# A change to a kernel

A Trainium2 kernel in raw Bass. Each change is traced through the code before it is run; then its result is given, and at the end why.

## The inputs

From the reference program:

~~~python
D_MODEL = 1024
BATCH = 1
SEQ = 256
DEPTH = 2
GDN_HEADS = D_MODEL // 256
GDN_DK = 128
GDN_DV = 128
GDN_CONV = 4
GDN_CHUNK = 64
MOBA_HEADS = D_MODEL // 128
MOBA_DH = 64
MOBA_BLOCK = 256
MOBA_TOPK = 3
MOBA_QCHUNK = 32
ROPE_DIMS = MOBA_DH // 4
ROPE_THETA = 500000.0
GDN_QK_W = GDN_HEADS * GDN_DK
GDN_V_W = GDN_HEADS * GDN_DV
MOBA_W = MOBA_HEADS * MOBA_DH
D_MIX = GDN_V_W + MOBA_W
IN_SPLITS = (GDN_QK_W, GDN_QK_W, GDN_V_W, GDN_HEADS, GDN_HEADS, GDN_V_W, MOBA_W, MOBA_W, MOBA_W)
N_IN = sum(IN_SPLITS)
D_FF = 256 * ((8 * D_MODEL // 3 + 255) // 256)
FFN_CONV = 3
DEEPNORM_ALPHA = (2 * DEPTH) ** 0.25
DEEPNORM_BETA = (8 * DEPTH) ** -0.25
LN_EPS = 1e-5
NORM_EPS = 1e-6
GRID_W = 64
CTX_LEN = 256
N_MIXERS = 2
RET_HEADS = 4
RET_QK_DIM = D_MODEL // RET_HEADS
RET_V_DIM = 2 * D_MODEL // RET_HEADS
RET_CHUNK = 128
NAT_HEAD_DIM = 32
NAT_HEADS = D_MODEL // NAT_HEAD_DIM
NAT_WIN_ROWS = 8
NAT_WIN_COLS = 16
MLP_HIDDEN = 4 * D_MODEL
ROPE_BASE = 10000.0
def setup_inputs(seed=0):
    out = dict(first_inputs(seed))
    for name, value in second_inputs(seed + 1).items():
        if name != "x":
            out[name + "_2"] = value
    return out
def setup_inputs(seed=0):
    import zlib
    import numpy as np
    out = dict(_drawn_inputs(seed))
    spreads = {}
    factors = {'gdn_norm_g': 8.0, 'ffn_conv_b': 8.0, 'ada_b_2': 3.209, 'nat_rpb_2': 64.0}
    for name, (base, spread) in spreads.items():
        noise = np.random.default_rng([zlib.crc32(name.encode()), seed]).standard_normal(out[name].shape)
        drawn = base * np.exp(spread * noise) if base else spread * noise
        out[name] = jnp.asarray(drawn.astype(out[name].dtype))
    for name, factor in factors.items():
        out[name] = (out[name] * factor).astype(out[name].dtype)
    return out
~~~

## The kernel

This version passes the check below. Parts that the changes do not touch are left out, as marked.

~~~python
from contextlib import ExitStack, contextmanager
import concourse.bass as bass
from concourse import mybir
F32 = mybir.dt.float32
F32R = mybir.dt.float32r
ALU = mybir.AluOpType
ACT = mybir.ActivationFunctionType
AX_X = mybir.AxisListType.X
P = 128
D = 1024
KT = D // P
SEQ = 256
NT = SEQ // P
# ... lines 14 to 16 left out
HG, CHUNK = 4, 64
N_CHUNKS = SEQ // CHUNK
HM, DH = 8, 64
D_FF = 2816
FT = D_FF // P
COL_A, COL_Z, COL_QB = 1536, 1544, 2056
# ... lines 23 to 25 left out
GRID_W = 64
RAW_SLOTS, SPLIT_SLOTS, UNIT = 4, 2, 2048
# ... lines 28 to 35 left out
C_MISC = C_NAT + GRID_W
C_FOLD = C_MISC + 2
C_REV = C_FOLD + 24
C_SEL = C_REV + P
C_END = C_SEL + 39
# ... lines 41 to 128 left out
class Lane:
    def __init__(self, name, eng):
        self.name, self.eng = name, eng
        self.made, self.used, self.loop, self.unit = {}, {}, None, 0
    def _value(self, kind, counts, sem):
# ... lines 134 to 137 left out
        step = per.get(f"{kind} {sem}", 0)
        return counts[sem] + i * step if step else counts[sem]
    def gives(self, sem, by=1):
        self.made[sem] = self.made.get(sem, 0) + by
        return by
    def takes(self, sem, by=1):
        self.used[sem] = self.used.get(sem, 0) + by
        return self._value("used", self.used, sem)
    def beyond(self, sem, ahead):
        return self._value("used", self.used, sem) + ahead
# ... lines 148 to 150 left out
    def turns(self, key, n):
# ... lines 152 to 154 left out
        before = {f"{kind} {sem}": v for kind, counts in kinds for sem, v in counts.items()}
# ... lines 156 to 160 left out
        for kind, counts in kinds:
            for sem, v in counts.items():
                if v != before.get(f"{kind} {sem}", 0):
                    found[f"{kind} {sem}"] = v - before.get(f"{kind} {sem}", 0)
                    counts[sem] += (n - 1) * found[f"{kind} {sem}"]
        assert found == per, (key, found)
def build(nc, a, out):
    with ExitStack() as ctx:
        held = {}
        def on(name):
            if name not in held:
                held[name] = ctx.enter_context(nc.semaphore(name))
            return held[name]
        def tensors(scope):
            return lambda name, shape, dt=F32: scope.enter_context(nc.sbuf_tensor(name, [P] + shape, dt))
        sb = tensors(ctx)
        cst = sb("cst", [C_END])
        raw = sb("raw", [RAW_SLOTS, UNIT])
        w_hi = sb("w_hi", [SPLIT_SLOTS, UNIT], F32R)
        w_lo = sb("w_lo", [SPLIT_SLOTS, UNIT], F32R)
        xs = sb("xs", [NT, D])
        rows = sb("rows", [3, P])
        par = sb("par", [3, P])
        rows2 = sb("rows2", [2, P])
        par2 = sb("par2", [2, P])
# ... lines 186 to 191 stand in the diff
        cs = sb1("cs", [KT, 54])
        sb1("edge1", [8])
        xt_hi = sb1("xt_hi", [KT, SEQ], F32R)
        xt_lo = sb1("xt_lo", [KT, SEQ], F32R)
# ... lines 196 to 199 left out
        v_beta = sa("v_beta", [NT, 512])
        k_bg = sa("k_bg", [NT, 512])
        k_dec = sa("k_dec", [NT, 512])
        kn = sa("kn", [HG, SEQ])
        dec_y = sa("dec_y", [NT, 512])
        d_inc = sa("d_inc", [NT, 512])
        d_beta = sa("d_beta", [NT, 512])
        a_mat = sa("a_mat", [NT, 512])
        attn = sa("attn", [NT, 512])
        att2 = sa("att2", [2, NT, 512])
        x_inv = sa("x_inv", [NT, 512])
# ... lines 211 to 216 left out
        qk_t = sa("qk_t", [2 * HM // 2, SEQ])
        pm = sa("pm", [2, 384])
        pm_t = sa("pm_t", [2, 384])
        rot = pm_t[:, :, :].rearrange("p b c -> p (b c)")[:, 0:512].rearrange("p (i t h c) -> p i t h c", i=4, t=NT,
# ... lines 221 to 226 stand in the diff
        squares = att2[:, :, :, :].rearrange("p a t n -> p (a t n)").rearrange("p (f c) -> p f c", f=8)
        m_lev = [attn[:, :, 0:HG * CHUNK], attn[:, :, HG * CHUNK:2 * HG * CHUNK]]
        pa.close()
        pb = ExitStack()
        sbb = tensors(pb)
        h_hi = sbb("h_hi", [FT, SEQ], F32R)
        h_lo = sbb("h_lo", [FT, SEQ], F32R)
# ... lines 234 to 293 left out
        ps = [ctx.enter_context(nc.psum_tensor(f"ps{i}", [P, 512], F32)) for i in range(8)]
        V, A, G, T = nc.vector, nc.scalar, nc.gpsimd, nc.tensor
        ident = cst[:, C_ID:C_ID + P]
        ones = cst[:, C_ONE:C_ONE + P]
# ... lines 298 to 302 left out
            return ap.unsqueeze(1).to_broadcast([P, n, ap.shape[1]])
        def fetch(sp, halves):
            s = sp.unit % RAW_SLOTS
            sp.unit += 1
            sp.eng.wait_ge(on("w_split"), sp.takes("w_split"))
# ... lines 308 to 328 stand in the diff
            v = w.rearrange("(k p) n -> p k n", p=P)
            return [v[:, :, bass.ds(c, P)] for c in (c0, c1)]
        def rows_unit(w, k0, c0, n_k=4, width=512):
            v = w.rearrange("(k p) n -> p k n", p=P)
            h = n_k // 2
            return [v[:, bass.ds(k0 + h * j, h), bass.ds(c0, width)] for j in range(2)]
        def split_hi(act):
            s, t = act.unit % RAW_SLOTS, act.unit % SPLIT_SLOTS
            act.unit += 1
# ... lines 338 to 341 left out
            for h in range(2):
                w = slice(h * UNIT // 2, (h + 1) * UNIT // 2)
                nc.scalar.activation(w_hi[:, t, w], raw[:, s, w], ACT.Copy).then_inc(on("w_hi"), act.gives("w_hi"))
        def split_lo_half(dve, h):
            s, t = dve.unit % RAW_SLOTS, dve.unit % SPLIT_SLOTS
            dve.unit += h
# ... lines 348 to 350 left out
        def split_lo(dve):
            split_lo_half(dve, 0)
            split_lo_half(dve, 1).then_inc(on("w_split"), dve.gives("w_split"))
        def unit_slot(pe):
            t = pe.unit % SPLIT_SLOTS
            pe.unit += 1
            pe.eng.wait_ge(on("w_split"), pe.takes("w_split"))
# ... lines 358 to 366 left out
        def release(pe, bank=7):
            t = (pe.unit - 1) % SPLIT_SLOTS
            T.matmul(ps[bank][:, 508:510], w_hi[:, t, 0:P], w_hi[:, t, 0:2], start=True, stop=True).then_inc(
# ... lines 370 to 381 left out
        def up_unit_early(pe, outs, x_hi, x_lo, sem, behind_norm):
# ... lines 383 to 387 left out
            pe.eng.wait_ge(on("w_hi"), 2 * (both - RAW_SLOTS) - 1)
# ... lines 389 to 398 left out
            else:
                pe.eng.wait_ge(on("w_split"), both)
            for k in range(KT):
                T.matmul(outs[0], w_lo[:, t, k * P:(k + 1) * P], x_hi[:, k, :], start=False, stop=k == KT - 1)
            pe.eng.wait_ge(on("w_split"), both)
# ... lines 404 to 423 left out
        def out_held(pe):
            held = {}
            for t in range(NT):
                x = slice(t * P, (t + 1) * P)
                for c in range(2):
# ... lines 429 to 437 left out
                    last.then_inc(on("y_ps"), pe.gives("y_ps"))
        def down_by_tile(pe):
            pe.eng.wait_ge(on("h"), pe.takes("h", 2))
            hi, lo = unit_slot(pe)
            for t in range(NT):
# ... lines 443 to 450 left out
                last.then_inc(on("y_ps"), pe.gives("y_ps"))
        def down_held(pe):
            held = {}
            for t in range(NT):
                x = slice(t * P, (t + 1) * P)
                for n in range(2):
# ... lines 457 to 460 left out
                    for j in range(2):
                        f = FT - 4 + 2 * n + j
                        for c in range(2):
                            w = slice(j * D + c * 512, j * D + (c + 1) * 512)
                            first, last = three(ps[2 * c + t][:, :], h_hi[:, f, x], h_lo[:, f, x], hi[:, w], lo[:, w],
                                                False, n == j == 1)
                            if j == c == 0 and t == n:
                                begun(pe, first)
# ... lines 469 to 496 stand in the diff
        UNIT_BANK = (0, 4, 5)
        def mixer_steps():
            head = ["gram", ("mt", 0), "vt", ("mt", 1), "turn", ("mt", 2), ("mt", 3)]
            attention = {("y", 1): ("ma", 0), ("y", 2): ("mb", 0), ("x", 2): ("mc", 0),
                         ("y", 3): ("ma", 1), ("y", 4): ("mb", 1), ("x", 4): ("mc", 1),
                         ("y", 5): ("ma", 2), "uw": ("mb", 2), ("ws", 0): ("mc", 2),
                         ("ov", 0): ("ma", 3), ("ws", 1): ("mb", 3), ("ov", 1): ("mc", 3)}
            rule = [(part, n) for n in range(1, 6) for part in "yx"] + ["uw"]
            for n in range(N_CHUNKS):
                early = [[], [], ["oa"], ["oc"]][n]
                rule += [("ws", n)] + [(part, 0) for part in early] + [("ov", n)]
                if n == 2:
                    rule += [("ob", 0)]
            rule += [("out", 0), ("oa", 1), ("ob", 1), ("oc", 1), ("out", 1)]
            order = head
            for step in rule:
                order += [step] + ([attention[step]] if step in attention else [])
            return order
        def hs(h):
            return slice(h * P, (h + 1) * P)
# ... lines 517 to 520 left out
        def pe_start(pe):
            pe.eng.wait_ge(on("warm"), pe.takes("warm"))
            pe_warm(3)
            pe.eng.wait_ge(on("ident_in"), pe.takes("ident_in", 16))
            for t in range(NT):
                pe.eng.wait_ge(on(f"x_in{t}"), pe.takes(f"x_in{t}", 16))
                for k in range(KT):
                    ins = T.transpose(ps[2 * t + k // 4][:, hs(k % 4)], xs[:, t, k * P:(k + 1) * P], ident)
                ins.then_inc(on("xnt_ps"), pe.gives("xnt_ps"))
            pe_warm(4)
        def pe_warm(n):
            for _ in range(n):
                T.matmul(ps[6][:, :], a_mat[:, 0, 0:P], a_mat[:, 0, :], start=True, stop=True)
        def pe_params(pe):
            pe.eng.wait_ge(on("rows_in"), pe.takes("rows_in", 16 * 8))
            for n in range(3):
                ins = T.transpose(ps[6][:, hs(n)], rows[:, n, :], ident)
            ins.then_inc(on("par_ps"), pe.gives("par_ps"))
        def pe_params2(pe):
            pe.eng.wait_ge(on("rows2_in"), pe.takes("rows2_in", 80))
            for n in range(2):
                ins = T.transpose(ps[7][:, hs(n)], rows2[:, n, :], ident)
            ins.then_inc(on("par2_ps"), pe.gives("par2_ps"))
        def pe_mixer(pe, l):
            for u in range(6):
# ... lines 546 to 554 left out
                if u == 0:
                    up_unit_early(pe, outs, xt_hi, xt_lo, "qkv_ps", l > 0)
                else:
                    up_unit(pe, outs, xt_hi, xt_lo, "qkv_ps")
                if u == 0:
# ... lines 560 to 565 stand in the diff
                if n == 1:
                    pe.eng.wait_ge(on("conv"), pe.takes("conv", 3))
# ... lines 568 to 573 stand in the diff
                        pe_step(pe, "kn")
                if n == 2:
                    pe.eng.wait_ge(on("tok_out"), pe.takes("tok_out", 4))
                if n < 3:
                    pe_step(pe, EARLY[n])
                if n == 2:
                    pe.eng.wait_ge(on("tok_out"), pe.takes("tok_out", 2))
# ... lines 581 to 594 stand in the diff
            pe.eng.wait_ge(on("mix_rule"), pe.takes("mix_rule", 2))
            out_held(pe)
            release(pe, 0)
        def pe_sums_end(pe):
            pe.eng.wait_ge(on("sums_row"), pe.takes("sums_row"))
            for t in range(NT):
                ins = T.matmul(ps[7][:, 320 + 16 * t:336 + 16 * t], sums_row[:, t * P:(t + 1) * P],
                               cst[:, C_FOLD:C_FOLD + 16], start=True, stop=True)
            ins.then_inc(on("ss_ps"), pe.gives("ss_ps"))
        def pe_step(pe, step):
            name, n = step if isinstance(step, tuple) else (step, 0)
            if name == "ss":
                pe.eng.wait_ge(on("lay_in"), pe.takes("lay_in", 64))
                pe.eng.wait_ge(on("sq"), pe.takes("sq", 4))
                for x in (xt_hi, xt_lo):
                    for k in range(KT):
                        T.matmul(ps[7][32 * (k % 4):32 * (k % 4) + 32, 64:64 + SEQ], ab[:, k, :], x[:, k, :].bitcast(F32),
                                 start=x is xt_hi and k < 4, stop=False)
                for f in range(8):
                    ins = T.matmul(ps[7][32 * (f % 4):32 * (f % 4) + 32, 64:64 + SEQ],
                                   cst[:, C_SEL + 7 - f:C_SEL + 39 - f], squares[:, f, :], start=False, stop=f >= 4)
                ins.then_inc(on("sums_ps"), pe.gives("sums_ps"))
            elif name == "gsum":
# ... lines 618 to 623 left out
                for t in range(NT):
                    T.matmul(ps[t][:, :], cst[:, C_BD:C_BD + P], dec_y[:, t, :], start=True, stop=True).then_inc(
# ... lines 626 to 646 left out
            elif name == "gram":
                for t in range(NT):
                    pe.eng.wait_ge(on("kn"), pe.takes("kn"))
# ... lines 650 to 656 left out
            elif name == "y":
                for t in range(NT):
                    pe.eng.wait_ge(on("x_inv"), pe.takes("x_inv"))
# ... lines 660 to 683 left out
            elif name == "uw":
                pe.eng.wait_ge(on("k_bg"), pe.takes("k_bg", 2))
# ... lines 686 to 700 left out
            elif name == "ws":
                t, half, other = n // 2, half_of(n % 2), half_of(1 - n % 2)
# ... lines 703 to 707 left out
                for h in range(HG):
                    ws = T.matmul(ps[4][other, hs(h)], w_t[:, h, tok], state[:, hs(h)], start=True, stop=True)
                    os_ = T.matmul(ps[t][half, hs(h)], qkv[:, h, tok], state[:, hs(h)], start=True, stop=True)
                ws.then_inc(on("ws_ps"), pe.gives("ws_ps"))
                os_.then_inc(on("os_ps"), pe.gives("os_ps"))
            elif name == "ov":
                t, lo = n // 2, CHUNK * (n % 2)
                half = slice(lo, lo + CHUNK)
# ... lines 716 to 769 left out
        def pe_norm(pe, src, bank=4, fold=False):
# ... lines 771 to 784 left out
        def pe_ffn(pe, l):
# ... lines 786 to 793 left out
            for j in range(FT // 2 - (2 if l + 1 < DEPTH else 1)):
# ... lines 795 to 809 left out
            else:
                down_by_tile(pe)
            if l + 1 == DEPTH:
                pe.eng.wait_ge(on("c_hi"), pe.takes("c_hi", NT))
            release(pe)
# ... lines 815 to 825 stand in the diff
            fetch_ada(sp, l, range(ADA_FIRST, ADA_UNITS))
            for c in range(2):
                after_ada(sp, l, c + 1)
                fetch(sp, rows_unit(w_out, 0, 512 * c))
# ... lines 830 to 832 left out
            with sp.turns("up", (FT - 2) // 4) as i:
# ... lines 834 to 836 left out
            for j in range(FT // 2):
                fetch(sp, rows_unit(w_down, 2 * j, 0, n_k=2, width=D))
        def pool_start(pool):
            G.memset(rows[:, :, :], 0.0).then_inc(on("p_step"), pool.gives("p_step"))
            G.memset(rows2[:, :, :], 0.0).then_inc(on("p_step"), pool.gives("p_step"))
            G.memset(cs[:, :, :], 0.0).then_inc(on("cs_zero"), pool.gives("cs_zero"))
# ... lines 843 to 857 left out
        def pool_params(pool, l):
# ... lines 859 to 863 left out
            def load(dst, src, sem="rows_in"):
                e.dma_start(dst, src).then_inc(on(sem), pool.gives(sem, 16))
# ... lines 866 to 885 left out
        def pool_mixer(pool, l):
# ... lines 887 to 889 left out
            for step in [*EARLY, *mixer_steps()]:
# ... lines 891 to 893 left out
                if name == "ss":
                    pool.eng.wait_ge(on("pow_in"), pool.takes("pow_in"))
                    G.tensor_tensor(gp[:, 64:80], gp[:, 64:80],
                                             cst[:, C_MISC:C_MISC + 1].to_broadcast([P, 16]), ALU.pow).then_inc(
                                                 on("pow_out"), pool.gives("pow_out"))
                elif name == "turn":
                    pool.eng.wait_ge(on("x_inv"), pool.takes("x_inv", NT))
# ... lines 901 to 903 left out
                    for t in range(NT):
# ... lines 905 to 907 left out
                        ins.then_inc(on("k_bg"), pool.gives("k_bg"))
# ... lines 909 to 912 left out
                elif name == "ob":
                    pool.eng.wait_ge(on("pow_in"), pool.takes("pow_in"))
                    at = 176 + 4 * n
                    G.tensor_tensor(gp[:, at:at + 4], gp[:, at:at + 4],
                                             cst[:, C_MISC:C_MISC + 1].to_broadcast([P, 4]), ALU.pow).then_inc(
# ... lines 918 to 922 left out
        def pool_norm(pool):
            for t in range(NT):
# ... lines 925 to 929 left out
                G.tensor_tensor(small[:, c:c + 1], small[:, c:c + 1],
                                         cst[:, C_MISC:C_MISC + 1], ALU.pow).then_inc(
                                             on("pow_out"), pool.gives("pow_out"))
        def act_copy(dst, src):
            return A.activation(dst, src, ACT.Copy)
        def act_start(act):
            act.started = 0
            act.used["w_used"] = 1
            for t in range(NT):
                act.eng.wait_ge(on("xnt_ps"), act.takes("xnt_ps"))
                for g in range(2):
                    act_copy(xt_hi[:, 4 * g:4 * g + 4, t * P:(t + 1) * P], heads(ps[2 * t + g][:, :], 4)).then_inc(
# ... lines 942 to 944 left out
        def act_params2(act):
            act.eng.wait_ge(on("par2_ps"), act.takes("par2_ps"))
            act_copy(par2[:, :, :], ps[7][:, 0:2 * P]).then_inc(on("par2"), act.gives("par2"))
            act.eng.wait_ge(on("par2"), act.given("par2"))
            act.eng.wait_ge(on("cs_zero"), act.takes("cs_zero"))
            A.activation(cs[:, :, 22:24], par2[:, 0, 64:80].rearrange("p (n k) -> p k n", n=2), ACT.Silu).then_inc(
                on("cs_in"), act.gives("cs_in"))
        def act_mixer(act, l):
            act.eng.wait_ge(on("par_ps"), act.takes("par_ps"))
            act_copy(par[:, :, :], ps[6][:, 0:3 * P]).then_inc(on("par"), act.gives("par"))
# ... lines 955 to 972 left out
            for n in range(4):
                if n < 3:
                    split_hi(act)
                else:
                    act_step(act, "kn")
                act.eng.wait_ge(on("proj_ps"), act.takes("proj_ps"))
                for t in range(NT):
                    src = ps[PROJ_BANK[n] + t][:, :]
                    if n == 0:
                        ins = A.activation(silu_z[:, t, :], src, ACT.Silu)
                    elif n == 3:
                        ins = act_copy(v_tok[:, t, :], src)
# ... lines 985 to 990 stand in the diff
            for step in mixer_steps():
                if step == ("x", 5):
                    split_hi(act)
                    split_hi(act)
                if step == ("out", 0):
                    act.eng.wait_ge(on("ada_used"), ADA_UNITS * (l + 1))
                    act_copy(ada_row, ps[5][:, :]).then_inc(on("ada_row"), act.gives("ada_row"))
                if step == ("out", 1):
                    split_hi(act)
                act_step(act, step)
            split_hi(act)
        def act_step(act, step):
            name, n = step if isinstance(step, tuple) else (step, 0)
            if name == "ss":
                act.eng.wait_ge(on("sums_ps"), act.takes("sums_ps"))
                act_copy(sums_row, ps[7][:, 64:64 + SEQ]).then_inc(on("sums_row"), act.gives("sums_row"))
# ... lines 1007 to 1030 left out
            elif name == "kn":
                for t in range(NT):
                    act.eng.wait_ge(on("rule_ps"), act.takes("rule_ps"))
                    act_copy(kn[:, :, t * P:(t + 1) * P], heads(ps[4 + 2 * t][:, :], HG)).then_inc(
                        on("kn"), act.gives("kn"))
            elif name == "y":
                for t in range(NT):
                    act.eng.wait_ge(on("yy_ps"), act.takes("yy_ps"))
                    act_copy(dec_y[:, t, 0:HG * CHUNK], ps[2 + t][:, 0:HG * CHUNK]).then_inc(on("yy"), act.gives("yy"))
            elif name == "uw":
# ... lines 1041 to 1045 left out
                for t in range(NT):
                    act.eng.wait_ge(on("rule_ps"), act.takes("rule_ps"))
                    act_copy(d_inc[:, t, :], ps[2 + t][:, :]).then_inc(on("uw"), act.gives("uw"))
            elif name == "out":
                act.eng.wait_ge(on("rule_ps"), act.takes("rule_ps"))
                act_copy(xt_hi[:, 0:HG, n * P:(n + 1) * P], heads(ps[n][:, :], HG)).then_inc(
# ... lines 1052 to 1065 left out
            elif name == "mb":
                for b in range(2):
                    act.eng.wait_ge(on("att_ps"), act.takes("att_ps"))
                    act_copy(pm_t[:, b, :], ps[6 + b][:, 0:3 * P]).then_inc(on("prob_t"), act.gives("prob_t"))
            elif name == "mc":
                for b in range(2):
                    r = slice(DH * b, DH * b + DH)
                    act.eng.wait_ge(on("att_ps"), act.takes("att_ps"))
                    act_copy(xt_hi[r, 4 + n, :], ps[6 + b][r, 0:2 * P]).then_inc(on("a_hi"), act.gives("a_hi"))
# ... lines 1075 to 1080 left out
        def act_norm(act, hi, bank=4):
            for t in range(NT):
                for g in range(2):
                    act.eng.wait_ge(on("xnt_ps"), act.takes("xnt_ps"))
                    act_copy(hi[:, 4 * g:4 * g + 4, t * P:(t + 1) * P], heads(ps[bank + 2 * t + g][:, :], 4)).then_inc(
                        on("x_hi"), act.gives("x_hi"))
            split_hi(act)
        def act_norm_mods(act, hi, gain, bias, fine):
            for t in range(NT):
                act.eng.wait_ge(on("xnt_ps"), act.takes("xnt_ps"))
                for g in range(2):
# ... lines 1092 to 1096 left out
                    act_copy(hi[:, 4 * g:4 * g + 4, t * P:(t + 1) * P], fine[:, t, 4 * g:4 * g + 4, :]).then_inc(
                        on("x_hi"), act.gives("x_hi"))
        def act_context(act, t):
# ... lines 1100 to 1105 left out
            act_copy(zt_hi[:, :, t * P:(t + 1) * P], xf1[:, t, :, :]).then_inc(on("c_hi"), act.gives("c_hi"))
        def act_ffn(act, l):
            def up(j, f):
                act.eng.wait_ge(on("up_ps"), act.takes("up_ps"))
                b = ps[4 + j % 4]
                for g in range(2):
                    A.activation(hid[:, j % 4, g, :], b[:, g * SEQ:(g + 1) * SEQ], ACT.Identity,
                                 scale=par[:, 1, bass.ds(f + FT * g, 1)],
                                 bias=par[:, 1, bass.ds(f + 44 + FT * g, 1)]).then_inc(
# ... lines 1115 to 1121 left out
            def up_end(j, f):
                act.eng.wait_ge(on("gated"), act.takes("gated"))
                act_copy(h_hi[:, bass.ds(f, 1), :], hid[:, j % 4, 1:2, :]).then_inc(on("h_hi"), act.gives("h_hi"))
            for j in range(2):
                up(j, j)
            with act.turns("up", (FT - 2) // 4) as i:
                for j in range(2, 6):
                    up(j, 4 * i + j)
            up_end(FT - 1, FT - 1)
            for n in range(FT // 2):
                if n + (2 if l + 1 < DEPTH else 1) < FT // 2:
                    split_hi(act)
                if l + 1 == DEPTH:
                    if n == 3:
                        act.eng.wait_ge(on("coef"), act.takes("coef"))
                        act_gates(act, (0, 1))
                    if n in (5, 7):
                        act_context(act, (n - 5) // 2)
        def dve_start(dve):
            dve.eng.sem_inc(on("w_split"), RAW_SLOTS)
            V.memset(a_mat[:, 0, :], 0.0).then_inc(on("warm"), dve.gives("warm"))
            for t in range(NT):
                dve.eng.wait_ge(on("xnt_ps"), dve.takes("xnt_ps"))
                for g in range(2):
                    dve.eng.wait_ge(on("x_hi"), dve.takes("x_hi"))
                    x = (slice(None), slice(4 * g, 4 * g + 4), slice(t * P, (t + 1) * P))
                    V.tensor_tensor(xt_lo[x], heads(ps[2 * t + g][:, :], 4), xt_hi[x].bitcast(F32),
                                            ALU.subtract).then_inc(on("xT"), dve.gives("xT"))
            for _ in range(SPLIT_SLOTS):
                split_lo(dve)
        def taps(dve, dst, src, weights):
            for d, w in enumerate(weights, 1):
                V.scalar_tensor_tensor(dst[:, d:SEQ], src[:, 0:SEQ - d], w, dst[:, d:SEQ], ALU.mult, ALU.add).then_inc(
                    on("v_step"), dve.gives("v_step"))
                dve.eng.wait_ge(on("v_step"), dve.given("v_step"))
        def dve_mixer(dve, l):
            dve.eng.wait_ge(on("par"), dve.takes("par"))
            for u in range(6):
                b = ps[UNIT_BANK[u % 3]]
                dve.eng.wait_ge(on("tap"), dve.takes("tap", 2))
                for g in range(2):
                    f = 2 * u + g
                    dst, src = qkv[:, f, :], b[:, g * SEQ:(g + 1) * SEQ]
# ... lines 1165 to 1205 left out
        def dve_step(dve, step):
# ... lines 1207 to 1249 left out
            elif name == "gsum":
# ... lines 1251 to 1263 left out
                for t in range(NT):
# ... lines 1265 to 1268 left out
                    tt(heads(d_beta[:, t, 0:HG * CHUNK], HG), heads(ps[t][:, HG * CHUNK:2 * HG * CHUNK], HG),
                       over_heads(cst[:, C_STRC:C_STRC + CHUNK], HG), ALU.mult).then_inc(
# ... lines 1271 to 1289 left out
            elif name == "gram":
# ... lines 1291 to 1294 left out
                for t in range(NT):
                    xi, xti, a_t = x_inv[:, t, own], xt_inv[:, t, own], att2[:, 0, t, own]
                    dve.eng.wait_ge(on("gram_ps"), dve.takes("gram_ps"))
                    tt(a_t, ps[t][:, own], d_beta[:, t, own], ALU.mult).then_inc(on("v_step"), dve.gives("v_step"))
# ... lines 1299 to 1302 left out
                    tt(heads(xi, HG), heads(xi, HG), id4, ALU.add).then_inc(on("x_inv"), dve.gives("x_inv"))
                    tt(att2[:, 1, t, own], ps[2 + t][:, own], d_inc[:, t, own], ALU.mult).then_inc(
# ... lines 1305 to 1310 left out
            elif name == "x":
                own = slice(0, HG * CHUNK)
                dve.eng.wait_ge(on("x_inv"), dve.given("x_inv"))
                dve.eng.wait_ge(on("xt_inv"), dve.given("xt_inv"))
                for t in range(NT):
# ... lines 1316 to 1318 left out
                    if n < 5:
                        tt(x_inv[:, t, own], x_inv[:, t, own], ps[t][:, own], ALU.subtract).then_inc(
                            on("x_inv"), dve.gives("x_inv"))
            elif name == "ws":
                t, half, other = n // 2, half_of(n % 2), half_of(1 - n % 2)
# ... lines 1324 to 1328 left out
                tt(a_mat[half, t, :], d_inc[other, t, :], ps[4][other, :], ALU.subtract).then_inc(
# ... lines 1330 to 1343 left out
            elif name == "oa":
# ... lines 1345 to 1350 left out
                tt(attn[:, t, :], attn[:, t, :], ps[2 + t][:, :], ALU.add).then_inc(
                    on("v_step"), dve.gives("v_step"))
            elif name == "ob":
# ... lines 1354 to 1359 left out
                tt(x_inv[:, t, :], attn[:, t, :], attn[:, t, :], ALU.mult).then_inc(
# ... lines 1361 to 1363 left out
                V.tensor_reduce(r, heads(x_inv[:, t, :], HG), AX_X, ALU.add).then_inc(
# ... lines 1365 to 1367 left out
            elif name == "oc":
# ... lines 1369 to 1373 left out
                tt(attn[:, t, :], attn[:, t, :], silu_z[:, t, :], ALU.mult).then_inc(
                    on("o_rule"), dve.gives("o_rule"))
            elif name == "out":
                t = n
                dve.eng.wait_ge(on("o_hi"), dve.takes("o_hi"))
                dst = (slice(None), slice(0, HG), slice(t * P, (t + 1) * P))
                tt(xt_lo[dst], heads(ps[t][:, :], HG), xt_hi[dst].bitcast(F32), ALU.subtract).then_inc(
                    on("mix_rule"), dve.gives("mix_rule"))
            elif name == "ma":
                for b in range(2):
                    m = 8 * b
                    dve.eng.wait_ge(on("ma_ps"), dve.takes("ma_ps"))
                    tt(pm[:, b, :], ps[6 + b][:, 0:3 * P], cst[:, C_CAUSAL:C_CAUSAL + 3 * P], ALU.add).then_inc(
# ... lines 1387 to 1431 left out
        def dve_norm(dve, n):
            bank = 4 - 4 * n
            def residual(t, c):
                dve.eng.wait_ge(on("y_ps"), dve.takes("y_ps"))
# ... lines 1436 to 1458 left out
            split_lo_half(dve, 1).then_inc(on("w_split"), dve.gives("w_split"))
            split_lo(dve)
        def dve_norm_last(dve, lo, hi, behind_sums):
            for t in range(NT):
                dve.eng.wait_ge(on("y_ps"), dve.takes("y_ps"))
# ... lines 1464 to 1481 left out
        def dve_ffn(dve, l):
            def up(j, f):
                b = ps[4 + j % 4]
                dve.eng.wait_ge(on("tap_f"), dve.takes("tap_f", 2))
                for d in (1, 2):
                    for g in range(2):
                        dst, src = hid[:, j % 4, g, :], b[:, g * SEQ:(g + 1) * SEQ]
# ... lines 1489 to 1552 left out
        def pe_turned(pe, src, banks, ends_unit=False):
# ... lines 1554 to 1559 left out
        def act_turned(act, t, banks, n):
# ... lines 1561 to 1565 left out
            for g in range(2):
# ... lines 1567 to 1571 left out
                act_copy(zt_hi[:, 4 * g:4 * g + 4, t * P:(t + 1) * P], fine[:, 4 * g:4 * g + 4, :]).then_inc(
# ... lines 1573 to 1588 left out
        def act_gates(act, streams):
            for s in streams:
                act.eng.wait_ge(on("gate_ps"), act.takes("gate_ps"))
                for j in range(2):
                    act_copy(gate_b[:, s, 512 * j:512 * j + 512], ps[4 + 2 * s + j][:, :]).then_inc(
                        on("gate_b"), act.gives("gate_b"))
        def half(c):
            return slice(512 * c, 512 * c + 512)
        def dve_ahead(dve, c, tiles):
            for t in tiles:
                V.tensor_tensor(y[:, t, half(c)], y[:, t, half(c)], gate_b[:, stream_of(t), half(c)], ALU.mult).then_inc(
# ... lines 1600 to 1604 left out
        def dve_half(dve, c, t, bank, form):
# ... lines 1606 to 1608 left out
            if form == "added":
                V.tensor_tensor(yt, yt, ps[bank][:, :], ALU.add).then_inc(on("y_add"), dve.gives("y_add"))
# ... lines 1611 to 1613 left out
            else:
                sem = "v_step" if form == "fresh" else "y_add"
                V.tensor_tensor(yt, ps[bank][:, :], gate, ALU.mult).then_inc(on(sem), dve.gives(sem))
# ... lines 1617 to 1640 left out
        def pe_down_norm4(pe, h_hi_, h_lo_, ready=None, y_banks=False):
            hi, lo = {}, {}
            def product(c, t, unit_ends=False):
                if c == 0 and ready:
                    pe.eng.wait_ge(on(ready), pe.takes(ready))
                if c == 1 and y_banks:
                    pe.eng.wait_ge(on("y_add"), pe.beyond("y_add", t + 1))
# ... lines 1648 to 1702 left out
        def pool_powers(pool, tiles):
            for t in tiles:
                pool.eng.wait_ge(on("pow_in"), pool.takes("pow_in"))
                c = 32 * (t % 2) + 16
                G.tensor_tensor(small[:, c:c + 1], small[:, c:c + 1], cst[:, C_MISC:C_MISC + 1], ALU.pow).then_inc(
# ... lines 1708 to 1785 left out
        def pe_head(pe, first_head=False, last_head=False):
# ... lines 1787 to 1837 left out
            else:
                down_unit(pe, rt_hi, rt_lo, ALL, ALL, ready="rt")
                down_unit(pe, rt_hi, rt_lo, ALL, ALL)
                pe.eng.wait_ge(on("y_add"), pe.beyond("y_add", 4))
# ... lines 1842 to 1850 left out
        def act_head(act):
# ... lines 1852 to 1858 left out
            for n in range(2):
                act.eng.wait_ge(on("proj_ps"), act.takes("proj_ps"))
                for f in range(2):
                    act_copy(rqk[:, n, f, 0:SEQ], ps[2 * n + f][:, 0:SEQ]).then_inc(
# ... lines 1863 to 1865 left out
            for t in ALL:
                act_copy(rv[:, t, :], ps[4 + t][:, :]).then_inc(on("rv"), act.gives("rv"))
# ... lines 1868 to 1872 left out
            for t in ALL:
                act.eng.wait_ge(on("rt_ps"), act.takes("rt_ps"))
                act_copy(rt_hi[:, :, t * P:(t + 1) * P], heads(ps[4 + t][:, :], 4)).then_inc(
# ... lines 1876 to 1984 left out
        def pool_ret(pool):
            with pool.turns("ret", RH):
                pool.eng.wait_ge(on("pow_in"), pool.takes("pow_in"))
                G.tensor_tensor(r_stat[:, :, 8], r_stat[:, :, 8],
                                         cst[:, C_MISC:C_MISC + 1].to_broadcast([P, 4]), ALU.pow).then_inc(
# ... lines 1990 to 1995 left out
        def mlp_program(lane, key, step):
            first, turn, last = mlp_order()
# ... lines 1998 to 2009 left out
        def sp_mlp(sp, l):
            w1, w2 = a["mlp_w1_2"][l], a["mlp_w2_2"][l]
            def step(what, b, c):
# ... lines 2013 to 2021 left out
        def pe_mlp(pe, l, tiles):
# ... lines 2023 to 2042 left out
            def step(what, b, c):
# ... lines 2044 to 2064 left out
        def act_mlp(act, tiles):
            streams = sorted({stream_of(t) for t in tiles})
            n_tok = len(tiles) * P
            def step(what, b, c):
                for j in range(2):
                    if what == "up":
# ... lines 2071 to 2075 left out
                        for f in range(2):
                            act.eng.wait_ge(on("hm"), act.takes("hm"))
                            act_copy(hh_hi[:, b, 2 * j + f, 0:n_tok], hm[:, 2 * j + f, 0:n_tok]).then_inc(
# ... lines 2079 to 2085 left out
        def dve_mlp(dve, tiles):
            n_tok = len(tiles) * P
            streams = sorted({stream_of(t) for t in tiles})
            def step(what, b, c):
# ... lines 2090 to 2158 left out
        def pool_nat(pool):
# ... lines 2160 to 2162 left out
            for f in range(NF):
                b = f % 2
                for h in range(4):
# ... lines 2166 to 2168 left out
                    G.tensor_tensor(nb_win[:, b, h, :, :], nb_win[:, b, h, :, :],
                                    over_heads(cst[:, C_NAT:C_NAT + GRID_W], 6), ALU.add).then_inc(
                                        on("n_bias"), pool.gives("n_bias"))
        def nb_windows(lane, f, heads_=(0, 1, 2, 3)):
            rpb = a["nat_rpb_2"]
            for h in heads_:
                for half in range(2):
                    src = bass.AP(rpb.tensor, (4 * f + h) * 15 * 31 + (5 - half) * 31 + 15 - (GRID_W - 1),
                                  [[1, GRID_W], [31, 6], [1, GRID_W]])
                    lane.eng.dma_start(nb_win[half * GRID_W:(half + 1) * GRID_W, f % 2, h, :, :], src).then_inc(
# ... lines 2179 to 2270 left out
        def act_nat(act):
            for c in range(2):
# ... lines 2273 to 2277 left out
                for t in ALL:
                    act_copy(nv[:, t, 512 * c:512 * c + 512], ps[4 * c + t][:, :]).then_inc(
                        on("nv"), act.gives("nv"))
            for f in range(NF):
                split_hi(act)
                act.eng.wait_ge(on("nqk_ps"), act.takes("nqk_ps"))
                src = ps[2 * (f % 2)][:, 0:SEQ].rearrange("p (g c) -> p g c", c=GRID_W)[:, :, ::-1]
# ... lines 2285 to 2544 left out
~~~

## The check

Each version is built for the chip and then run in the instruction-level simulator with its race detector on. The run must end, and the outputs must be finite and agree with the reference within bounds. A version can fail by a data race, a semaphore race, a deadlock, NaN or inf, wrong values, a read of memory that it has not written, or a refusal by the build. The simulator fills memory that was never written with NaN and refuses most reads of bytes that still belong to an earlier tile.

## Change 1, to the kernel above

~~~diff
--- before.py
+++ after.py
@@ -186,6 +186,7 @@
         mod = sb("mod", [DEPTH, 48, 2])
         coef = sb("coef", [7, 2, KT])
         small = sb("small", [64])
+        ada_ahead = sb("ada_ahead", [512])
         one = ExitStack()
         sb1 = tensors(one)
         lay = sb1("lay", [136 + 32 * KT])
@@ -221,6 +222,9 @@
                                                                                   h=HM)
         ms = sa("ms", [16])
         ada_row = k_tok[:, 0, :]
+        ada_home = [[b[:, :, :].rearrange("p t n -> p (t n)") for b in pair]
+                    for pair in ((v_beta, k_bg), (k_dec, kn.rearrange("p (t h) n -> p t (h n)", t=NT)), (d_inc, d_beta),
+                                 (a_mat, attn))]
         sums_row = k_tok[:, 1, 0:SEQ]
         ab = lay[:, 136:136 + 32 * KT].rearrange("p (k n) -> p k n", n=32)
         w_t = d_beta[:, :, :].rearrange("p t (h c) -> p (t h c)", h=4).rearrange("p (h c) -> p h c", h=HG)
@@ -308,21 +312,28 @@
             for n, src in enumerate(halves):
                 dst = raw[:, s, n * 1024:(n + 1) * 1024].rearrange("p (k c) -> p k c", k=src.shape[1])
                 sp.eng.dma_start(dst, src).then_inc(on(f"raw_full{s}"), sp.gives(f"raw_full{s}", 16))
+        def load_ada(sp, l, n, homes):
+            full = f"ada_full{n % RAW_SLOTS}"
+            for dst, src in zip(homes, rows_unit(a["ada_w_2"][l], 4 * (n % 2), 512 * (n // 2))):
+                sp.eng.dma_start(dst.rearrange("p (k c) -> p k c", k=2), src).then_inc(on(full), sp.gives(full, 16))
+        def fetch_ada_ahead(sp, l, n):
+            if n >= RAW_SLOTS:
+                sp.eng.wait_ge(on("ada_used"), ADA_UNITS * l + n - RAW_SLOTS + 1)
+            load_ada(sp, l, n, ada_home[n % RAW_SLOTS])
         def fetch_ada(sp, l, units):
             for n in units:
-                s, u = sp.unit % RAW_SLOTS, ADA_UNITS * l + n
-                assert s == ada_slot(u), (s, u)
+                s, m = sp.unit % RAW_SLOTS, n - ADA_AHEAD
+                assert s == ada_slot(ADA_UNITS * l + n), (s, l, n)
                 sp.unit += 1
-                if n < RAW_SLOTS:
-                    sp.eng.wait_ge(on("w_split"), sp.beyond("w_split", n + 1))
+                if m < RAW_SLOTS:
+                    sp.eng.wait_ge(on("w_split"), sp.beyond("w_split", m + 1))
+                    sp.eng.wait_ge(on("ada_used"), ADA_UNITS * l + n - RAW_SLOTS + 1)
                 elif ADA_FIRST + 2 <= n < ADA_FIRST + RAW_SLOTS:
                     sp.eng.wait_ge(on("w_split"), sp.beyond("w_split", n - ADA_FIRST + 1))
                 else:
                     held = n - RAW_SLOTS if n < ADA_FIRST or n >= ADA_FIRST + RAW_SLOTS else n - 2
                     sp.eng.wait_ge(on("ada_used"), ADA_UNITS * l + held + 1)
-                for half, src in enumerate(rows_unit(a["ada_w_2"][l], 4 * (n % 2), 512 * (n // 2))):
-                    dst = raw[:, s, half * 1024:(half + 1) * 1024].rearrange("p (k c) -> p k c", k=2)
-                    sp.eng.dma_start(dst, src).then_inc(on(f"ada_full{u % RAW_SLOTS}"), 16)
+                load_ada(sp, l, n, [raw[:, s, half * 1024:(half + 1) * 1024] for half in range(2)])
         def after_ada(sp, l, n):
             sp.eng.wait_ge(on("ada_used"), ADA_UNITS * (l + 1) - RAW_SLOTS + n)
         def cols_unit(w, c0, c1):
@@ -469,28 +480,39 @@
                             if n == j == 1:
                                 last.then_inc(on("y_ps"), pe.gives("y_ps"))
         ADA_UNITS = 24
-        ADA_AT = {"begin": 1, ("mt", 1): 1, "turn": 1, ("mt", 3): 3, ("x", 1): 2, ("mb", 0): 1, ("mc", 0): 1, ("ma", 1): 1,
-                  ("x", 3): 2, ("mb", 1): 1, ("mc", 1): 1, ("ma", 2): 1, ("x", 5): 1, ("mb", 2): 1, ("mc", 2): 1,
-                  ("ma", 3): 1, ("ws", 1): 1, ("mc", 3): 1, ("ws", 2): 1, ("ov", 2): 1}
+        ADA_AHEAD = 8
+        AHEAD_AT = {3: 2, 4: 1, 5: 1, 6: 1, 7: 1, 8: 1, 9: 1}
+        ADA_AT = {"begin": 1, "turn": 1, ("mt", 3): 2, ("x", 1): 1, ("mb", 0): 1, ("mc", 0): 1, ("ma", 1): 1,
+                  ("x", 3): 1, ("mb", 1): 1, ("mc", 1): 1, ("x", 5): 1, ("mb", 2): 1, ("ma", 3): 1, ("ws", 1): 1,
+                  ("ws", 2): 1}
         ADA_FIRST = 16
         def ada_slot(u):
-            n = u % ADA_UNITS
-            return (14 + u // ADA_UNITS * (18 + FT + FT // 2) + u + (2 if n >= ADA_FIRST else 0)) % RAW_SLOTS
+            l, n = u // ADA_UNITS, u % ADA_UNITS
+            m = n - ADA_AHEAD
+            return (14 + l * (18 + FT + FT // 2 + ADA_UNITS - ADA_AHEAD) + m + (2 if n >= ADA_FIRST else 0)) % RAW_SLOTS
         def pe_ada(pe, n):
             for _ in range(n):
-                u, j = pe.atom, pe.atom % 2
-                g, s = pe.atom % ADA_UNITS // 2, ada_slot(pe.atom)
+                n, j = pe.atom % ADA_UNITS, pe.atom % 2
+                g, ahead = n // 2, n < ADA_AHEAD
+                bank = ps[6] if ahead else ps[5]
+                if ahead:
+                    halves = ada_home[n % RAW_SLOTS]
+                else:
+                    s = ada_slot(pe.atom)
+                    halves = [raw[:, s, half * 1024:(half + 1) * 1024] for half in range(2)]
+                full = f"ada_full{n % RAW_SLOTS}"
                 pe.atom += 1
-                pe.eng.wait_ge(on(f"ada_full{u % RAW_SLOTS}"), 32 * (u // RAW_SLOTS + 1))
+                pe.eng.wait_ge(on(full), pe.takes(full, 32))
                 for k in range(4):
-                    ins = T.matmul(ps[5][32 * k:32 * k + 32, :], cs[:, 4 * j + k, 22 - 2 * g:54 - 2 * g],
-                                   raw[:, s, 512 * k:512 * k + 512], start=g == j == 0,
-                                   stop=g == ADA_UNITS // 2 - 1 and j == 1)
+                    ins = T.matmul(bank[32 * k:32 * k + 32, :], cs[:, 4 * j + k, 22 - 2 * g:54 - 2 * g],
+                                   halves[k // 2][:, 512 * (k % 2):512 * (k % 2) + 512], start=n in (0, ADA_AHEAD),
+                                   stop=n in (ADA_AHEAD - 1, ADA_UNITS - 1))
                 ins.then_inc(on("ada_used"), 1)
         def pe_fold(pe):
             for f in range(4):
-                ins = T.matmul(ps[3][:, 24 * f:24 * f + 24], ada_row[:, hs(f)], cst[:, C_FOLD:C_FOLD + 24],
-                               start=True, stop=True)
+                for row in (ada_ahead, ada_row):
+                    ins = T.matmul(ps[3][:, 24 * f:24 * f + 24], row[:, hs(f)], cst[:, C_FOLD:C_FOLD + 24],
+                                   start=row is ada_ahead, stop=row is ada_row)
             ins.then_inc(on("fold_ps"), pe.gives("fold_ps"))
         EARLY = ("ss", "gate", "gsum")
         PROJ_BANK = (2, 0, 4, 2)
@@ -560,6 +582,7 @@
                     pe_params(pe)
                     if l == 0:
                         pe_params2(pe)
+                pe_ada(pe, AHEAD_AT.get(u, 0))
             if l == 0:
                 pe.eng.wait_ge(on("cst_in"), pe.takes("cst_in", 16))
             for n in range(4):
@@ -568,6 +591,7 @@
                 for j in range(2):
                     rows_product(pe, [[ps[PROJ_BANK[n] + t][:, :]] for t in range(NT)], xt_hi, xt_lo,
                                  range(4 * j, 4 * j + 4), j == 0, j == 1, "proj_ps" if j else None)
+                    pe_ada(pe, AHEAD_AT.get(6 + 2 * n + j, 0))
                     if n == 1 and j == 0:
                         pe_sums_end(pe)
                     if n == 3 and j == 0:
@@ -581,14 +605,14 @@
                     pe_step(pe, "kt")
             pe.eng.wait_ge(on("gate_act"), pe.takes("gate_act", 4))
             release(pe)
-            assert sum(ADA_AT.get(step, 0) for step in ["begin", *mixer_steps()]) == ADA_UNITS
+            assert sum(ADA_AT.get(step, 0) for step in ["begin", *mixer_steps()]) == ADA_UNITS - ADA_AHEAD
             pe_ada(pe, ADA_AT["begin"])
             pe.eng.wait_ge(on("tok_out"), pe.takes("tok_out", 2))
             for step in mixer_steps()[:-1]:
                 pe_step(pe, step)
                 pe_ada(pe, ADA_AT.get(step, 0))
             pe.eng.wait_ge(on("mix_att"), pe.takes("mix_att"))
-            pe.eng.wait_ge(on("ada_row"), pe.takes("ada_row"))
+            pe.eng.wait_ge(on("ada_row"), pe.takes("ada_row", 2))
             for c in range(2):
                 rows_product(pe, [[ps[4 + 2 * c + t][:, :]] for t in range(NT)], xt_hi, xt_lo, range(4, 8), True,
                              False, None, behind_first=(lambda: pe_step(pe, ("out", 1))) if c == 1 else None)
@@ -815,11 +839,18 @@
         def sp_layer(sp, l):
             w_in, w_out, w_up, w_down = a["w_in"][l], a["w_out"][l], a["w_up"][l], a["w_down"][l]
             for u in range(6):
+                if u == 4:
+                    if l:
+                        sp.eng.wait_ge(on("y_ps"), sp.takes("y_ps", 8))
+                    for n in range(RAW_SLOTS):
+                        fetch_ada_ahead(sp, l, n)
                 fetch(sp, cols_unit(w_in, 256 * u, 256 * u + P))
-            for c0 in (COL_Z, COL_QB, COL_QB + 512, COL_QB + 1024):
+            for n, c0 in enumerate((COL_Z, COL_QB, COL_QB + 512, COL_QB + 1024)):
                 for j in range(2):
                     fetch(sp, rows_unit(w_in, 4 * j, c0))
-            fetch_ada(sp, l, range(ADA_FIRST))
+                    for m in {(1, 1): (4, 5), (2, 0): (6,), (2, 1): (7,)}.get((n, j), ()):
+                        fetch_ada_ahead(sp, l, m)
+            fetch_ada(sp, l, range(ADA_AHEAD, ADA_FIRST))
             for c in range(2):
                 sp.eng.wait_ge(on("ada_used"), ADA_UNITS * l + ADA_FIRST - RAW_SLOTS + c + 1)
                 fetch(sp, rows_unit(w_out, 4, 512 * c))
@@ -985,6 +1016,9 @@
                     else:
                         ins = act_copy(qk_tok[:, t, HM * (n - 1):HM * n, :], heads(src, HM))
                     ins.then_inc(on("tok_out"), act.gives("tok_out"))
+                if n == 1:
+                    act.eng.wait_ge(on("ada_used"), ADA_UNITS * l + ADA_AHEAD)
+                    act_copy(ada_ahead[:, :], ps[6][:, :]).then_inc(on("ada_row"), act.gives("ada_row"))
                 if n < 3:
                     split_hi(act)
                     act_step(act, EARLY[n])
~~~

### Trace

1. Hunks, in order.
 - Allocation: `ada_ahead`, 512 fp32 (2 KiB per partition).
 - `ada_home`: four pairs of 1024-element views, (v_beta, k_bg), (k_dec, kn), (d_inc, d_beta), (a_mat, attn).
 - `load_ada`, `fetch_ada_ahead`, `fetch_ada`: SP DMAs into homes or `raw`; semaphores `ada_full0..3`, `ada_used`, `w_split`.
 - Constants, `ada_slot`, `pe_ada`, `pe_fold`: first 8 atoms accumulate in ps[6], the other 16 in ps[5]; the fold adds two rows in ps[3].
 - `pe_mixer`: `AHEAD_AT` calls; count 16; `ada_row` taken twice.
 - `sp_layer`: loads 0..3 before unit 4, 4..7 among the rows units, 8..15 through `raw`.
 - `act_mixer`: ps[6] copied to `ada_ahead` at n == 1.

2. Counts. `AHEAD_AT` sums to 2+1+1+1+1+1+1 = 8. The new `ADA_AT`: begin 1, turn 1, ("mt",3) 2, ("x",1) 1, mb0, mc0, ma1 3, ("x",3) 1, mb1, mc1 2, ("x",5) 1, mb2 1, ma3 1, ws1 1, ws2 1, which is 16. The assertion holds. Atoms 0..7 use ps[6], with `start` at 0 and `stop` at 7; atoms 8..23 use ps[5], with `start` at 8 and `stop` at 23.

3. Do slots agree? Units before the raw ADA loads are 6 + 8 = 14, and for atom 8 of layer 0 `ada_slot` gives (14+0)%4 = 2, which is `sp.unit % 4` at unit 14. Atom 15 gives 21%4 = 1. Atom 16 adds 2 for the two w_out units, 24%4 = 0, and SP's unit is then 14+8+2 = 24. The layer stride is 18+22+11+16 = 67: 14+16+4 = 34 for the mixer, 22 up, 11 down. Modulo 4, this also agrees with no unit being fetched ahead of layer 0's unit 0.

4. Feed and deadlock of the early atoms. PE runs atoms 0,1 after u=3, 2 after u=4, 3 after u=5, 4 and 5 in n=0, 6 and 7 in n=1. Load 4 waits `ada_used` >= 1, load 5 >= 2, load 6 >= 3, load 7 >= 4. Load 7 follows the fetch of unit 11, which needs `w_split` >= 12, the split of unit 7; PE asks for atom 7 after unit 9. No cycle appears there. `ada_full0..3` receive 32 per load and PE takes 32 per atom, six atoms per semaphore per layer. A second load into one home waits for its former atom, so two loads never share the count in flight.

5. The fold. In ps[3], for each f, `start=row is ada_ahead` clears the bank's bits, then `ada_row` adds to the 24 columns just written. The Trainium skill states that `first_mm` clears bits and leaves data; f=0 is complete before f=1 clears them. That closes it.

6. ps[6] between ACT and PE. `act_copy(ada_ahead[:, :], ps[6][:, :])` waits for `ADA_UNITS * l + ADA_AHEAD`. The "kt" step then writes ps[6] at n=2, and "kn" again at n=3. Does PE wait for the copy? After the n=2 step PE takes two more `tok_out`, which ACT makes at n=2, behind the copy in its FIFO. That closes on printed lines. At u=0 `pe_params` also uses ps[6], and ACT reads it into `par` before atom 0 at u=3; the waits for bank reuse at u=3 are left out.

7. Layer 1 homes. The homes belong to a scope that is closed before `h_hi` and `h_lo` are allocated, so they can overlap the FFN tensors. SP waits for `y_ps` 8 (four from `out_held`, four from down) before load 0 of layer 1, so those PE reads have ended.

8. Layer 0 homes. The wait above stands under `if l:`, so layer 0 has none. What else uses homes at the start? `V.memset(a_mat[:, 0, :], 0.0).then_inc(on("warm"), ...)` in `dve_start` writes a_mat; `pe_warm` reads it, `T.matmul(ps[6][:, :], a_mat[:, 0, 0:P], a_mat[:, 0, :], ...)`, three times after `warm` and four times more after the x transposes in `pe_start`. Home 3 is `(a_mat, attn)`, so `load_ada(sp, 0, 3, ...)` writes a_mat's 1024 elements, the memset's 512 among them.

9. When can SP issue load 3 of layer 0? `fetch` waits `w_split` for `sp.takes("w_split")`, so units 0..3 wait for 1, 2, 3, 4. The first line of `dve_start` is `dve.eng.sem_inc(on("w_split"), RAW_SLOTS)`, which gives 4 at once and stands before the memset. Then at u == 4 the four early loads come before `fetch` of unit 4, whose wait for 5 would need the first split. `fetch_ada_ahead` waits only for `n >= RAW_SLOTS`; loads 0..3 wait for nothing.

10. Does another chain order them? For the memset, SP would need a wait on `warm`, on something DVE makes later, or on something PE makes after its own wait on `warm`; the value 4 needs no split and proves only that the increment ran. For the PE reads, SP would need a PE signal made after `pe_warm(4)`; the first printed SP wait on `ada_used` comes with load 4, after load 3 on the queue. PE's wait for `ada_full3` orders its atom 3 after the DMA, but says nothing of the memset or of the warm reads before it. SP's start-up code is among the left-out lines; nothing printed there supplies such a wait, and step 3 agrees, modulo 4, with no unit being fetched in it.

11. Consequence. The SP DMA into `a_mat[:, 0, :]` and the DVE memset are two unordered writes, and the DMA and the seven warm matmuls are an unordered write and reads. Should the memset land late, atom 3 would read zeros; otherwise the warm matmuls read weights, whose product in ps[6] is overwritten by transposes and never used. Whatever the timing does to values, the race detector looks for order, and there is none.

12. Remaining places. Other homes at layer 0: v_beta, k_bg, k_dec, kn, d_inc, d_beta and attn are written by steps from EARLY onward. The ACT writer of kn is at n=3, after atom 5's read of that home at n=0. The DVE lines writing the rest early are partly left out. Operand shapes: each home half is 1024 long, split `k=2` of 512, and `halves[k // 2][:, 512 * (k % 2):...]` covers k=0..3. The merged kn view is contiguous. Both moving and stationary operands are SBUF fp32, as before.

13. Weighing. Counts, slots, the fold and the ps[6] handover close. The a_mat overlap at the start of layer 0 does not: it exists on every schedule as a missing order and is met first, near the start of the run. The forecast is a data race between load 3's DMA and the warm-up memset or warm-up matmuls on `a_mat`; an unseen start-up wait on SP is the main way it could close.

Verdict before the run: it fails with a data race (chance of passing: 8 in 100).

### Result

The version failed with a data race.

~~~text
RaceCondition: Single-core race (core 0)
WRITE(a_mat) without proper synchronization with prior op READ(a_mat) which is PE instruction #21, but this WRITE is only synchronized with PE instructions through #0. The current op is SDMA packets on HWDGE queue of SP (qSPDynamicHW) engines 0,1,2,3,4,5,6,7,8,9,10,11,12,13,14,15 (#17 on engine 0).
Prior Instruction I-6850 :  PE Matmult out=[dt.float32@ps6_set:[[512, 128], [1, 512]]] in=[dt.float32@a_mat_set:[[1024, 128], [1, 512]], dt.float32@a_mat_set:[[1024, 128], [1, 128]]] start_tensor_calc=True stop_tensor_calc=True tile_size=(128, 128) tile_position=(0, 0) 
Current Instruction I-73 :  SP DMACopy out=[dt.float32@a_mat_set:[[1024, 128], [512, 2], [1, 512]]] in=[dt.float32@in_ada_w_2_set+3146240:[[6144, 128], [786432, 2], [1, 512]]] queue=qSPDynamicHW mode=Copy oob_is_err=True cce_op=AluOpType.bypass single_packet=False ant_dge_precooked=True  update:S[ada_full3]+=16
~~~

## Trying a fix

Steps 9 and 10 found it: I-73 is layer 0's load 3 into `a_mat`; I-6850, PE #21, is a `pe_warm` read, and SP is ordered only through PE #0. The load needs a later PE signal, from an existing semaphore: a new one finds the pool empty.

~~~diff
--- before.py
+++ after.py
@@ -844,4 +844,6 @@
                         sp.eng.wait_ge(on("y_ps"), sp.takes("y_ps", 8))
                     for n in range(RAW_SLOTS):
+                        if l == 0 and n == 3:
+                            sp.eng.wait_ge(on("qkv_ps"), 1)
                         fetch_ada_ahead(sp, l, n)
                 fetch(sp, cols_unit(w_in, 256 * u, 256 * u + P))
~~~

PE passes `qkv_ps` to `up_unit_early` for unit 0, after `pe_start` and all warm reads; its increment is likely in a left-out line. The warm reads follow `warm`, so the memset is ordered too. Unit 0 was fetched before this wait and needs no later SP load, so no cycle appears; later increments are in PE order. A second race over the homes, in left-out writers or layer 1, is the main remaining risk. Chance of passing: 76 in 100.

The patched version deadlocked.

~~~text
DeadlockException: Deadlock detected!
simulate(): machine quiescent with 39 timeline(s) still parked — deadlock:
  core 0 I-1142: parked on SemWait { wait: SyncWait { sync_type: semaphore, id: 137, ant_name: Some("yy_ps"), wait_mode: sem_ge_imm, wait_value: Some(10), wait_reg: None }, receive_overhead_ns: 8 }
  core 0 I-1569: parked on SemWait { wait: SyncWait { sync_type: semaphore, id: 137, ant_name: Some("yy_ps"), wait_mode: sem_ge_imm, wait_value: Some(9), wait_reg: None }, receive_overhead_ns: 8 }
  core 0 I-1571: parked on DeviceAcquire { device: Engine { engine: Activation, component: WAIT_STAGE }, role: OTHER, parts: DeviceParts { mask: 65535, mode: 0 } }
  core 0 I-1573: parked on DeviceAcquire { device: Engine { engine: Activation, component: WAIT_STAGE }, role: OTHER, parts: DeviceParts { mask: 65535, mode: 0 } }
[cut]
~~~

### A second try, on top of the first

The first race is gone; the deadlock it hid shows. The message, cut after four timelines, has one wait on `yy_ps` >= 9, the first copy of `("y", 5)`: earlier steps take eight. PE never gives it. By `ADA_AT`, PE runs 8 atoms early and 10 more by `("mb", 1)`, so `("mc", 1)`, just before `("y", 5)`, asks for atom 18. Its load waits for `w_split` beyond 16 ordinary units by 3, that is 19: the first `w_out` unit's split, 4 + 15. ACT makes that split only at `("x", 5)`, behind `("y", 5)`. The change's new `ADA_AT` closed this cycle. Atoms 18 to 23 must come after those splits. Their former places, from `("mc", 2)` on, are known to work, whereas an earlier split would need left-out lines.

~~~diff
--- before.py
+++ after.py
@@ -484,6 +484,6 @@
         AHEAD_AT = {3: 2, 4: 1, 5: 1, 6: 1, 7: 1, 8: 1, 9: 1}
         ADA_AT = {"begin": 1, "turn": 1, ("mt", 3): 2, ("x", 1): 1, ("mb", 0): 1, ("mc", 0): 1, ("ma", 1): 1,
-                  ("x", 3): 1, ("mb", 1): 1, ("mc", 1): 1, ("x", 5): 1, ("mb", 2): 1, ("ma", 3): 1, ("ws", 1): 1,
-                  ("ws", 2): 1}
+                  ("x", 3): 1, ("mb", 1): 1, ("mc", 2): 1, ("ma", 3): 1, ("ws", 1): 1, ("mc", 3): 1,
+                  ("ws", 2): 1, ("ov", 2): 1}
         ADA_FIRST = 16
         def ada_slot(u):
~~~

The sum stays 16. Atoms 16 and 17 run by `("mb", 1)` and need only `ada_used` 15 and 16; atoms 18 to 23 sit where the passing kernel had them, and the last precedes `("out", 0)`, where ACT waits for all 24. The slots and the order of the loads do not move. What remains is a race or wrong value later in layer 0 or over layer 1's homes, which the halted run may not have reached. Chance of passing: 70 in 100.

The patched version passed the check.

The run confirms both patches together, the added wait and the repaired `ADA_AT`; the first alone deadlocked, the second was not run alone, and nothing was run on a chip. They cure the race and the deadlock and keep the homes. The first guessed that left-out code increments `qkv_ps`, and the run got past that wait; it orders load 3 behind a signal from unit 0's product, later than the warm reads need. "finds the pool empty" rests on nothing printed. That ACT makes the first `w_out` split only at `("x", 5)` rests partly on left-out lines, which hold some of the earlier splits. "need only `ada_used` 15 and 16" is false: the two `w_out` fetches before them also wait for `w_split` 15 and 16.

## Why change 1 failed

The deciding rule comes from the first message: a DMA's write needs synchronization with an earlier PE read of the same bytes. Before the change no printed line made a_mat a DMA target, and the memset and warm lines passed the check.

The second rule is about a cycle through in-order queues. A step that waits for a load holds up its queue, so whatever frees the load's slot must not wait, directly or through other queues, for a later step of that queue. The old `ADA_AT` kept it: its atom 18 came at `("mc", 2)`, after `("x", 5)`.

On a chip the race spoils no output by the named read, because its product is overwritten; a memset landing late would zero weights of atom 3. Whether that happens is not run and unclear.

The trace in hindsight. Steps 8 to 10 decided the race. The race detector met it first, and it hid the deadlock. Step 2 counted the atoms right, and step 4 looked for a cycle only among atoms 0 to 7; no step followed the waits of the loads from 16 on, of which 18 and 19 wait for the splits of the first two `w_out` units. The repair of `ADA_AT` shows that this placement had to be traced as well as summed.

False: step 11, "whose product in ps[6] is overwritten by transposes". The three transposes of `pe_params` cover columns 0 to 383; columns 384 to 511 are first overwritten by atom 0 with `start`.

Step 10's open doubt, SP's left-out start-up code, is settled: SP was ordered only through PE #0. The memset pair was never reported by itself. Step 6's reuse waits at u=3 and step 12's early DVE writers rested on left-out lines; the patched version keeps both as they were and passed.

To carry over. When a load is moved early into a buffer borrowed from later work, list every start-up use of that buffer, warm-up memsets and matmuls included, and find the wait that orders the DMA behind each; a count that a credit given in advance already reaches supplies none. When the steps that use the loads are moved too, check for each moved step what frees the slot of its load, and that this does not wait, through any chain, for a later step of the moved step's queue.
